# A change to a kernel

A Trainium2 kernel in Tile. Each change is traced through the code before it is run; then its result is given, and at the end why.

## The inputs

From the reference program:

~~~python
D_MODEL = 1024
BATCH = 1
SEQ = 1024
DEPTH = 1
CTX_LEN = 256
GRID_W = 64
D_MIX = D_MODEL
W_A = D_MIX // 4
W_B = D_MIX // 4
W_C = D_MIX // 4
W_D = D_MIX - W_A - W_B - W_C
MLSTM_HEADS = 4
MLSTM_HD = W_A // MLSTM_HEADS
MLSTM_CHUNK = 64
SGU_GROUPS = 4
SGU_GD = W_B // SGU_GROUPS
SGU_CHUNK = 128
CONV_WIDTH = 31
CONV_PAD = CONV_WIDTH // 2
S5_P = 16
S5_GROUPS = W_D // S5_P
S5_N = 64
D_FF = -(-8 * D_MODEL // (3 * 256)) * 256
ALPHA = (2 * DEPTH) ** 0.25
BETA = (8 * DEPTH) ** -0.25
LN_EPS = 1e-5
OFF_B = 4 * W_A + 4 * MLSTM_HEADS
OFF_C = OFF_B + 2 * W_B
OFF_D = OFF_C + 2 * W_C
P_IN = OFF_D + W_D
_first_inputs = first_inputs
_narrow_inputs = first_inputs
CHUNK = 64
Q_BLOCK = 128
PLE_DIM = 256
EPS = 1e-6
ROPE_THETA = 500000.0
RET_HEADS = 8
RET_DK = 64
RET_DV = 64
RET_THETA = 10000.0
RET_W = RET_HEADS * RET_DV
DSA_HEADS = 8
DSA_HEAD_DIM = 64
DSA_ROPE = DSA_HEAD_DIM // 4
DSA_NOPE = DSA_HEAD_DIM - DSA_ROPE
DSA_LATENT = 128
DSA_VDIM = 64
TOPK_MAX = 256
def setup_inputs(seed=0):
    out = dict(first_inputs(seed))
    for name, value in second_inputs(seed + 1).items():
        if name != "x":
            out[name + "_2"] = value
    return out
def setup_inputs(seed=0):
    import zlib
    import numpy as np
    out = dict(_drawn_inputs(seed))
    spreads = {}
    factors = {'s5_glu_b': 8.0,
     'norm_mix_2': 7.404,
     'ret_norm_2': 8.0,
     'kv_norm_2': 8.0,
     'w_uk_2': 5.832,
     'norm_ple_2': 64.0,
     'p_2': 3.643,
     'w_ple_gate_2': 5.474,
     'w_ple_proj_2': 3.646}
    for name, (base, spread) in spreads.items():
        noise = np.random.default_rng([zlib.crc32(name.encode()), seed]).standard_normal(out[name].shape)
        drawn = base * np.exp(spread * noise) if base else spread * noise
        out[name] = jnp.asarray(drawn.astype(out[name].dtype))
    for name, factor in factors.items():
        out[name] = (out[name] * factor).astype(out[name].dtype)
    return out
~~~

## The kernel

This version passes the check below. Parts that the changes do not touch are left out, as marked.

~~~python
import heapq
import math
import numpy as np
from contextlib import ExitStack
from itertools import chain
import concourse.bass as bass
import concourse.tile as tile
from concourse import mybir
F32 = mybir.dt.float32
F32R = mybir.dt.float32r
I32 = mybir.dt.int32
AF = mybir.ActivationFunctionType
# ... lines 13 to 19 left out
DFF = 2816
# ... lines 21 to 59 left out
def dap(t, off, ap):
    return bass.AP(tensor=t.tensor, offset=t.offset + off, ap=ap)
def pipe(items, background=None):
    items = iter(items)
    open_ = []
    more = True
    while more or open_:
        g = next(items, None)
        if g is None:
            more = False
        else:
            open_.append(g)
        open_ = [g for g in open_ if next(g, None) is not None]
        if background is not None:
            background()
def steps(n):
    for _ in range(n):
        yield 1
def rounds(items, dt):
    items = iter(items)
    open_ = []
    more = True
    while more or open_:
        g = next(items, None)
        if g is None:
            more = False
        else:
            open_.append(g)
        open_ = [g for g in open_ if next(g, None) is not None]
        yield dt
def merge(*streams):
    h = [(t, i, g) for i, (t, g) in enumerate(streams)]
    heapq.heapify(h)
    while h:
        t, i, g = heapq.heappop(h)
        dt = next(g, None)
        if dt is not None:
            heapq.heappush(h, (t + dt, i, g))
# ... lines 98 to 104 stand in the diff
        self.sm = es.enter_context(tc.tile_pool(name="sm", bufs=4))
        self.mm = es.enter_context(tc.tile_pool(name="mm", bufs=4, space=PSUM))
# ... lines 107 to 112 stand in the diff
        if len(shape) == 2:
            return t
        nm = "abcd"[:len(shape) - 1]
        return t.rearrange(f"p ({' '.join(nm)}) -> p {' '.join(nm)}", **dict(zip(nm, shape[1:])))
    def wpage(self, name, dt=F32R, shape=[128, 1024]):
        return self.page(name, dt, shape)
    def ctile(self, shape, name, dt=F32):
        return self.const.tile(shape, dt, name=name)
    def colvec(self, dst, src, off, n):
        self.nc.sync.dma_start(dst, dap(src, off, [[1, 128], [128, n // 128]]))
# ... lines 123 to 125 left out
    def bcast(self, dst, src, off, n):
        self.nc.sync.dma_start(dst, dap(src, off, [[0, 128], [1, n]]))
    def wload(self, src_ap, shape, scale=None):
        raw = self.raw(shape)
        self.nc.sync.dma_start(raw, src_ap)
        hi = self.wpage("whi", shape=shape)
        lo = self.wpage("wlo", shape=shape)
        self.split(hi, lo, raw, scale)
        return hi, lo
    def raw(self, shape=[128, 1024]):
        return self.view(self.rp.tile([128, 1024], F32, name="raw", tag="raw"), shape)
    def split(self, hi, lo, raw, scale=None):
        nc = self.nc
        if scale is None:
            nc.scalar.activation(hi, raw, AF.Copy)
            nc.vector.tensor_tensor(lo, raw, hi, op=ALU.subtract)
        else:
            nc.scalar.activation(hi, raw, AF.Copy, scale=scale)
            nc.vector.scalar_tensor_tensor(lo, raw, scale, hi, op0=ALU.mult, op1=ALU.subtract)
    def gemm(self, ps, pairs):
        nc = self.nc
        n = len(pairs)
        for k, ((ah, al), (bh, bl)) in enumerate(pairs):
            nc.tensor.matmul(ps, ah, bh, start=k == 0, stop=False)
            nc.tensor.matmul(ps, ah, bl, start=False, stop=False)
            nc.tensor.matmul(ps, al, bh, start=False, stop=k == n - 1)
    def gemm_steps(self, ps, pairs, c, first=False):
        nc = self.nc
        n = len(pairs)
        for k, ((ah, al), (bh, bl)) in enumerate(pairs):
            if k % c == 0 and not (first and k == 0):
                yield 1
            nc.tensor.matmul(ps, ah, bh, start=k == 0, stop=False)
            nc.tensor.matmul(ps, ah, bl, start=False, stop=False)
            nc.tensor.matmul(ps, al, bh, start=False, stop=k == n - 1)
# ... lines 161 to 168 left out
    def ln_stats(self, v):
        nc = self.nc
        W = v.shape[1]
        n = -(-W // 512)
        st = self.sm.tile([128, n, 6], F32, name="ln_st")
        for i in range(n):
            nc.vector.bn_stats(st[:, i, :], v[:, i * (W // n):(i + 1) * (W // n)])
        mv = self.sm.tile([128, 2], F32, name="ln_mv")
        nc.vector.bn_aggr(mv, st)
# ... lines 178 to 197 left out
def wo_load(k, w_out, wo):
    nc, page = k.nc, k.page
    mn = k.col('mlstm_norm_w')
    for kk in range(8):
        raw = k.raw()
        nc.sync.dma_start(raw, dap(w_out, kk * 131072, [[1024, 128], [1, 1024]]))
        hl = page("whi", F32R), page("wlo", F32R)
        k.split(*hl, raw, mn[:, kk:kk + 1] if kk < 2 else None)
        wo.append(hl)
        yield 4
class Front:
    def __init__(self, k, y_s, mod_s, x, wo, w_fi, have, act, res, res2):
        self.k, self.y_s, self.mod_s, self.x, self.wo, self.w_fi, self.have, self.act, self.res, self.res2 = k, y_s, mod_s, x, wo, w_fi, have, act, res, res2
        self.B, self.acc, self.hf = {n: [] for n in ('11', '21', '22', 't1', 't2', 't3', 't4')}, {}, []
    def setup(self):
# ... lines 213 to 216 left out
        self.s1, self.t1 = s1, t1 = cols[:, 2], cols[:, 3]
        nc.vector.scalar_tensor_tensor(s1, cols[:, 0], 1.0, k.col('ln1_w'), op0=ALU.add, op1=ALU.mult)
        nc.vector.scalar_tensor_tensor(t1, cols[:, 0], 1.0, k.col('ln1_b'), op0=ALU.add, op1=ALU.mult)
        nc.vector.tensor_add(t1, t1, cols[:, 1])
        self.g1b = k.page("g1b")
        k.bcast(self.g1b, mod_s, 2048, 1024)
    def items(self):
        while len(self.wo) < 8 or not self.have.issuperset(('mod', 'sgu', 'conv', 's5', ('y', 3))):
            yield iter(())
        self.setup()
        for t in YT:
            while ('y', t) not in self.have:
                yield iter(())
            yield self.tile_in(t)
        for _ in range(WF):
            yield iter(())
        self.ffn = Ffn(self.k, self.B, self.w_fi, self.act)
        yield self.ffn.first()
    def tile_in(self, t):
        k, nc, page, wo = self.k, self.k.nc, self.k.page, self.wo
# ... lines 237 to 241 left out
        for g in range(2):
            pt = k.ax.tile([128, 512], F32, name="ax")
# ... lines 244 to 246 left out
            nc.vector.tensor_tensor(yl[:, g * 512:g * 512 + 512], pt, yh[:, g * 512:g * 512 + 512], op=ALU.subtract)
# ... lines 248 to 250 left out
        for _ in range(WA):
            yield 1
        for g in range(2):
            ps = k.mm.tile([128, 512], F32, name="mm")
            cs = slice(g * 512, g * 512 + 512)
            pairs = [((yh[:, i * 128:i * 128 + 128], yl[:, i * 128:i * 128 + 128]), (wo[i][0][:, cs], wo[i][1][:, cs])) for i in range(8)]
            if t == YT[-1]:
                yield from k.gemm_steps(ps, pairs, GS, g == 0)
            else:
                k.gemm(ps, pairs)
# ... lines 261 to 263 left out
        for _ in range(WB):
# ... lines 265 to 277 left out
        pt = k.ax.tile([128, 512], F32, name="ax")
# ... lines 279 to 281 left out
    def low_half(self):
        k, nc, page, s1, t1 = self.k, self.k.nc, self.k.page, self.s1, self.t1
        for i in range(8):
            if i and i % HC == 0:
                yield 1
            if i % 2 == 0:
                ph = [page(f"h{c}{i}", F32R, [128, 2, 512]) for c in "hl"]
                hf = page(f"hf{i}", shape=[128, 2, 512])
            hi, lo, f = ph[0][:, i % 2], ph[1][:, i % 2], hf[:, i % 2]
            pt = self.turned(0, i)
            nc.scalar.activation(hi, pt, AF.Identity, scale=s1[:, i:i + 1], bias=t1[:, i:i + 1])
            if i in HTA:
                nc.scalar.activation(f, pt, AF.Identity, scale=s1[:, i:i + 1], bias=t1[:, i:i + 1])
            else:
                nc.vector.tensor_scalar(f, pt, s1[:, i:i + 1], t1[:, i:i + 1], op0=ALU.mult, op1=ALU.add)
            (nc.vector if i % 2 else nc.gpsimd).tensor_tensor(lo, f, hi, op=ALU.subtract)
            self.B['11' if i < 4 else '21'].append((hi, lo))
            self.hf.append(f)
    def high_half(self):
        k, nc, page, s1, t1, hf, B = self.k, self.k.nc, self.k.page, self.s1, self.t1, self.hf, self.B
        fs, sp = [], {}
        def split(n, i, x):
            if i % 2 == 0:
                sp[n] = [page(f"{n}{c}{i}", F32R, [128, 2, 512]) for c in "hl"]
            hi, lo = (x[:, i % 2] for x in sp[n])
            nc.scalar.activation(hi, x, AF.Copy)
            nc.vector.tensor_tensor(lo, x, hi, op=ALU.subtract)
            B[n].append((hi, lo))
        for i in range(4):
            if i:
                yield 1
            f = page(f"hg{i}", shape=[128, 2, 512])
            fs.append(f)
            for q in range(2):
                c = slice(i + 4 * q, i + 4 * q + 1)
                nc.scalar.activation(f[:, q], self.turned(1, i + 4 * q), AF.Identity, scale=s1[:, c], bias=t1[:, c])
            nc.vector.tensor_tensor(hf[i], f[:, 0], hf[i], op=ALU.subtract)
            split('t1', i, hf[i])
# ... lines 320 to 371 stand in the diff
        return ps
    def one(self, j):
        k, nc = self.k, self.k.nc
        self.o[j] = e = k.page("fe", shape=[128, 2, 512])
        nc.scalar.activation(e[:, 1], self.prod(j, '11', '11', k.mm), AF.Copy)
        yield 1
        nc.vector.tensor_tensor(e[:, 0], self.prod(j, '12', '21', k.mm), e[:, 1], op=ALU.add)
        nc.scalar.activation(e[:, 0], e[:, 0], AF.Silu)
# ... lines 380 to 388 stand in the diff
        nc.vector.tensor_tensor(e[:, 1], self.prod(j, 's4', '22', k.ax), u[:, 1], op=ALU.add)
        nc.scalar.activation(e[:, 1], e[:, 1], AF.Silu)
        yield 1
        ps = self.prod(j, 's3', 't3', k.ax)
        nc.vector.tensor_tensor(u[:, 1], ps, u[:, 1], op=ALU.add)
        nc.vector.tensor_tensor(u[:, 0], ps, u[:, 0], op=ALU.add)
        nc.vector.tensor_tensor(e[:, 1], u[:, 1], e[:, 1], op=ALU.mult)
    def four(self, j):
        k, nc = self.k, self.k.nc
        e, u = self.o.pop(j)
        nc.vector.tensor_tensor(u[:, 0], self.prod(j, '22', 't4', k.mm), u[:, 0], op=ALU.add)
        nc.vector.tensor_tensor(e[:, 0], u[:, 0], e[:, 0], op=ALU.mult)
        e = e.rearrange("p a b -> p (a b)")
# ... lines 402 to 442 stand in the diff
    nc, page, acc, res, res2, act = k.nc, k.page, {}, front.res, front.res2, front.act
    front.acc.clear()
    keep, g2 = front.ffn.keep, []
    def residual():
        aw, ab = page("aw"), page("ab")
        for p, w in ((aw, ln1_w), (ab, ln1_b)):
            k.bcast(p, w, 0, 1024)
            nc.gpsimd.tensor_scalar(p, p, ALPHA, None, op0=ALU.mult)
        yield 1
# ... lines 452 to 499 stand in the diff
            pass
        acts, wf = nxt
# ... lines 502 to 509 stand in the diff
            b2b = page("b2b")
            k.bcast(b2b, ln2_b, 0, 1024)
            pre_sink()
        else:
            ahead = load(FBLOCKS[n + 1])
            nxt = next(ahead)
        def item(t):
            v = acc[t]
# ... lines 518 to 520 left out
                ps = k.ax.tile([128, 512], F32, name="ax")
                k.gemm(ps, [((a[0][:, ts], a[1][:, ts]), (w[0][:, cs], w[1][:, cs])) for a, w in zip(acts, wf)])
                nc.vector.tensor_tensor(v[:, cs], ps, v[:, cs], op=ALU.add)
            if last:
# ... lines 525 to 532 left out
                (nc.vector if t in B2D else nc.gpsimd).tensor_tensor(v, v, b2b, op=ALU.add)
                nc.sync.dma_start(dap(x2_s, t * 131072, [[1024, 128], [1, 1024]]), v)
                yield from steps(BB)
                yield from sink(t, v, xT)
        items = (item(t) for t in range(8))
        if last:
            pipe(chain(items, after()), background)
        else:
# ... lines 541 to 548 stand in the diff
MAGIC = 12582912.0
TWO_PI = 2.0 * math.pi
def pi_split(scale):
    v = TWO_PI * scale
    e = math.floor(math.log2(v))
    q = 2.0 ** (e - 7)
    c1 = math.floor(v / q) * q
    q2 = 2.0 ** (e - 16)
# ... lines 557 to 572 left out
def host_c():
    f = np.float32
    S, H = 1024, 8
# ... lines 576 to 592 left out
class StageC:
    def __init__(self, k, es, out, I, S):
        self.out, self.done, self.x3, self.yT, self.bg, self.bgr = out, set(), {}, {}, None, 0
# ... lines 596 to 602 left out
    def begin(self):
# ... lines 604 to 607 left out
        self.sc = {}
        for ts in ((3,), (4, 2), (5, 1), (6, 0), (7,)):
            p = k.page(f"score{ts[0]}")
            o = 0
            for t in ts:
                self.sc[t] = p[:, o:o + 128 * (t + 1)]
# ... lines 614 to 642 left out
        eng2.tensor_tensor(ov, a, b, op=ALU.add)
    def load_w0(self):
        self.w0, self.w0l = self.wblock_start(0)
        for _ in range(NW0):
            next(self.w0l)
    def presplit(self):
        k, nc, w = self.k, self.k.nc, self.I['w_in']
        for b, (c0, n) in enumerate(WBLOCKS):
# ... lines 651 to 668 stand in the diff
        k, I = self.k, self.I
        return (I['w_out'], k.col('ret_norm_2'), 4), (I['w_gate'], k.col('norm_ple_2'), 8)
    def wlate_at(self, m, kk, i):
        return dap(self.S['wlp'], ((m * 2 + i) * 8 + kk) * 131072, [[1024, 128], [1, 1024]])
    def wsplit_at(self, b, kk, i, n):
        return dap(self.S['wsp'], (i * 28 + b * 4 + kk // 2) * 131072, [[1024, 128], [1, 2 * n]])
    def wblock_start(self, b):
        out = []
        return out, self.wblock_load(b, out)
    def wblock_load(self, b, out):
        k, nc, n = self.k, self.k.nc, WBLOCKS[b][1]
        for kk in range(0, 8, 2):
            hl = [k.wpage(nm, shape=[128, 2, n]) for nm in ("whi", "wlo")]
            for i, x in enumerate(hl):
                nc.sync.dma_start(x.rearrange("p a b -> p (a b)").bitcast(F32), self.wsplit_at(b, kk, i, n))
            for j in range(2):
                out.append((hl[0][:, j], hl[1][:, j]))
# ... lines 686 to 704 left out
    def transposed(self, x, sb=None):
# ... lines 706 to 708 left out
        for g in range(2):
            pt = k.ax.tile([128, 4, 128], F32, name="ax")
            for i in range(4):
                nc.tensor.transpose(pt[:, i], x[:, g * 512 + i * 128:g * 512 + i * 128 + 128], k.ident)
            if sb is not None:
# ... lines 714 to 721 left out
            nc.vector.tensor_tensor(l[:, g * 4:g * 4 + 4], pt, h[:, g * 4:g * 4 + 4], op=ALU.subtract)
# ... lines 723 to 725 left out
        ps = k.mm.tile([128, n], F32, name="mm")
# ... lines 727 to 729 left out
    def block0(self, t):
        k, nc = self.k, self.k.nc
        for _ in self.w0l:
            pass
        ps = self.proj(t, self.w0, 440)
        B = k.page("b0")
        b, sq, scr = B[:, :440], B[:, 440:568], B[:, 696:1024]
        ikd = B[:, 568:696].rearrange("p (a b) -> p a b", a=4)
        nc.scalar.activation(b, ps, AF.Copy, scale=self.rr[:, t:t + 1])
# ... lines 739 to 741 left out
        nc.scalar.activation(sq, b[:, :128], AF.Square, accum_out=ms)
# ... lines 743 to 756 left out
        pt = k.ax.tile([128, 3, 128], F32, name="ax")
# ... lines 758 to 763 left out
        nc.vector.tensor_tensor(pe[32:48, ts], pt[:16, 1], pe[0:16, ts], op=ALU.subtract)
        ks = self.ks
        nc.scalar.activation(ks[:, ts], pt[:, 2], AF.Copy)
        for q in (32, 96):
            nc.vector.tensor_tensor(ks[q:q + 32, ts], pt[q:q + 32, 2], ks[q:q + 32, ts], op=ALU.subtract)
        if t < 2:
            return
        for g in range(2):
            pq = k.ax.tile([128, 4, 128], F32, name="ax")
# ... lines 773 to 776 left out
            nc.vector.tensor_tensor(qs[64:, gs], pq[64:], qs[64:, gs], op=ALU.subtract)
        yield from steps(BF)
        w = 128 * (t + 1)
        sc = self.sc[t]
        rel = k.page("rel", F32, [128, 2, 512])
        for s0 in range(0, w, 512):
            s1 = min(w, s0 + 512)
            for h in range(8):
                ps = k.ax.tile([128, 512], F32, name="ax")
                nc.tensor.matmul(ps[:, :s1 - s0], qs[:, h], ks[:, s0:s1], start=True, stop=True)
                re = rel[:, h % 2, :s1 - s0]
                nc.scalar.activation(re, ps[:, :s1 - s0], AF.Relu, scale=32.0 ** -0.5)
                if h == 0:
                    nc.vector.tensor_scalar(sc[:, s0:s1], re, wi[:, 0:1], None, op0=ALU.mult)
                else:
                    nc.vector.scalar_tensor_tensor(sc[:, s0:s1], re, wi[:, h:h + 1], sc[:, s0:s1], op0=ALU.mult, op1=ALU.add)
        nc.vector.memset(sc[:64, w - 64:], -1.0e38)
# ... lines 794 to 796 left out
    def search(self):
        k, nc = self.k, self.k.nc
        n_sel = 256
        for t in range(2):
            nc.gpsimd.memset(self.sc[t], 0.0)
            nc.gpsimd.memset(self.sc[t][:64, t * 128 + 64:], BIG)
# ... lines 803 to 807 left out
        for j, t in enumerate(tl):
# ... lines 809 to 813 left out
        def count(cand, cnt):
            for j, t in enumerate(tl):
                x = self.sc[t]
# ... lines 817 to 847 left out
    def masks(self):
        k, nc, n_sel, th = self.k, self.k.nc, 256, self.th
        for j, t in enumerate(range(2, 8)):
            x = self.sc[t]
# ... lines 852 to 876 left out
            nc.vector.scalar_tensor_tensor(x, a[:, :w], OFF, x, op0=ALU.mult, op1=ALU.subtract)
            self.done.add(('mask', t))
            yield 1
    def blocks(self):
        defs = [self.dsa_q, self.dsa_g]
        defs += [lambda W, pr=pr: self.retention_pair(pr, W) for pr in range(4)]
        W, ld = self.W0
        for i, f in enumerate(defs):
            for _ in ld:
                pass
# ... lines 887 to 890 left out
            for t, it in enumerate(f(cur)):
                yield it
                if t == PRE and i + 1 < len(defs):
                    W, ld = self.wblock_start(i + 2)
                    next(ld)
                    next(ld)
# ... lines 897 to 915 left out
    def retention_pair(self, pr, W):
# ... lines 917 to 922 left out
        def item(t):
            ps = self.proj(t, W, 512)
            A = k.page("rA")
            qk = A[:, :256].rearrange("p (h d) -> p h d", h=4)
            v = A[:, 768:896]
            kz = A[:, 896:1024].rearrange("p (h d) -> p h d", h=2)
            qt = A[:, 256:512].rearrange("p (a s) -> p a s", a=2)
            ptm = A[:, 512:768].rearrange("p (a s) -> p a s", a=2)
            self.rotary(qk, ps[:, :256].rearrange("p (h d) -> p h d", h=4), t, 4, 0, 32, A[:, 256:768], nc.gpsimd)
# ... lines 932 to 944 left out
            for h in range(2):
                hs = slice(h * 64, h * 64 + 64)
                st = k.ax.tile([128, 128], F32, name="ax")
                nc.tensor.matmul(st, qt[hs, 1], qt[hs, 0], start=True, stop=True)
                nc.vector.tensor_tensor(ptm[:, h], st, dm[:, h], op=ALU.mult)
            yield 1
            po = k.ax.tile([128, 2, 64], F32, name="ax")
# ... lines 952 to 956 left out
            if t < 7:
                pn = k.ax.tile([128, 128], F32, name="ax")
                nc.tensor.matmul(pn, A[:, 896:1024], v, start=True, stop=True)
# ... lines 960 to 965 left out
        def last():
            yield from item(7)
            if pr == 3:
                self.wl = self.weights()
                for _ in range(NWL):
# ... lines 971 to 973 left out
        yield last()
    def retention_finish(self, pr, o, sg):
# ... lines 976 to 980 left out
        nc.vector.tensor_tensor(ov, ov, mu[:, :, None].to_broadcast([128, 16, 64]), op=ALU.subtract)
        yield 1
        sq = k.page("rsq")
        nc.scalar.activation(sq, o, AF.Square)
        va = k.sm.tile([128, 16], F32, name="gva", bufs=2)
        nc.vector.tensor_reduce(va, sq.rearrange("p (n d) -> p n d", d=64), axis=AX.X, op=ALU.add)
# ... lines 987 to 991 left out
    def dsa_q(self, W):
        k, nc = self.k, self.k.nc
        r8 = self.r8
        def item(t):
            ps = self.proj(t, W, 512)
            A = k.page("dq")
            q = A[:, :512].rearrange("p (a b) -> p a b", a=8)
            nc.scalar.activation(q.rearrange("p a b -> p (a b)"), ps, AF.Copy, scale=r8[:, t:t + 1])
            self.rotary(q[:, :, :16], q[:, :, :16], t, 8, 32, 8, A[:, 512:], nc.gpsimd)
# ... lines 1001 to 1012 left out
    def keys(self):
# ... lines 1014 to 1016 left out
        def prep():
# ... lines 1018 to 1021 left out
            rv = k.raw([128, 512])
# ... lines 1023 to 1027 left out
            k.split(*X['u'], ue)
            vp = k.page("vhl", dt=F32R)
            X['v'] = vp[:, :512], vp[:, 512:]
            k.split(*X['v'], rv)
            X['c'] = k.page("cTh", dt=F32R), k.page("cTl", dt=F32R)
            k.split(*X['c'], self.cT)
        def key(h):
# ... lines 1035 to 1037 left out
            for g in range(2):
# ... lines 1039 to 1042 left out
                nc.vector.tensor_tensor(K_[64:, gs], ps[64:], K_[64:, gs], op=ALU.subtract)
            nc.sync.dma_start(K_[0:16].bitcast(F32), self.peT[0:16].bitcast(F32))
            nc.sync.dma_start(K_[64:80].bitcast(F32), self.peT[32:48].bitcast(F32))
            self.KS.append(K_)
        def value(t):
# ... lines 1048 to 1050 left out
            for j in range(2):
# ... lines 1052 to 1055 left out
                self.V.append(vp[:, j])
# ... lines 1057 to 1061 left out
    def queries(self, t):
# ... lines 1063 to 1073 left out
        for g in range(2):
            pq = k.ax.tile([128, 4, 128], F32, name="ax")
# ... lines 1076 to 1079 left out
            nc.vector.tensor_tensor(ql[:, gs], pq, qh[:, gs], op=ALU.subtract)
        yield dg, qh, ql
    def attention(self):
# ... lines 1083 to 1087 left out
        for t in range(8):
            while t >= 2 and ('mask', t) not in self.done:
# ... lines 1090 to 1093 left out
            for h in range(8):
# ... lines 1095 to 1099 left out
                for _ in range(LW.count(h) if t == 0 else LOADS.get((t, h), 0)):
# ... lines 1101 to 1106 left out
        for _ in wl:
            pass
# ... lines 1109 to 1114 left out
    def weights(self):
        k, nc = self.k, self.k.nc
        self.wo, self.wg = [], []
        for m, dst in enumerate((self.wo, self.wg)):
            for kk in range(8):
                hl = k.wpage("whi"), k.wpage("wlo")
                for i, x in enumerate(hl):
                    nc.sync.dma_start(x.bitcast(F32), self.wlate_at(m, kk, i))
                dst.append(hl)
                yield None
    def out_part(self, t, src, w0, base, dst):
        k, nc = self.k, self.k.nc
        while src == 'dsa' and (src, t) not in self.done:
# ... lines 1128 to 1130 left out
        if src == 'ret':
            y = k.page("yo", shape=[128, 512])
            nc.sync.dma_start(y, dap(self.S[src], t * 65536, [[512, 128], [1, 512]]))
        for _ in range(OA):
            yield 1
        if src == 'ret':
            hl = k.page("yohl", F32R, [128, 2, 4, 128])
            pt = k.ax.tile([128, 4, 128], F32, name="ax")
            for i in range(4):
                nc.tensor.transpose(pt[:, i], y[:, i * 128:i * 128 + 128], k.ident)
            nc.scalar.activation(hl[:, 0], pt, AF.Copy)
            nc.vector.tensor_tensor(hl[:, 1], pt, hl[:, 0], op=ALU.subtract)
            for _ in range(OB):
                yield 1
        else:
            hl = self.yT.pop(t)
        while len(self.wo) < w0 + 4:
            yield 1
        for g in range(2):
            cs = slice(g * 512, g * 512 + 512)
            ps = k.mm.tile([128, 512], F32, name="mm")
            k.gemm(ps, [((hl[:, 0, i], hl[:, 1, i]), (self.wo[w0 + i][0][:, cs], self.wo[w0 + i][1][:, cs])) for i in range(4)])
            nc.vector.tensor_tensor(x[:, cs], ps, x[:, cs], op=ALU.add)
        if dst == 'x3' and t >= KEEP:
            self.x3[t] = x
        else:
            nc.sync.dma_start(dap(self.S[dst], t * 131072, [[1024, 128], [1, 1024]]), x)
        self.done.add((dst, t))
# ... lines 1159 to 1162 left out
    def head(self, t, h, dg, qh, ql, den, po, pts):
# ... lines 1164 to 1168 left out
        for c in range(nch):
# ... lines 1170 to 1174 left out
            nc.vector.tensor_tensor_reduce(L[:, s], ps[:, :n], self.sc[t][:, s], 1.0, 3.0e38 if c == 0 else mx[:, 0:1],
                                           op0=ALU.add, op1=ALU.min, accum_out=mx[:, c:c + 1])
        nc.scalar.activation(L[:, :w], L[:, :w], AF.Exp, scale=-1.0, bias=mx[:, nch - 1:nch], accum_out=den[:, h:h + 1])
        for _ in range(HA if t < 4 else HB):
# ... lines 1179 to 1182 left out
            pt = k.ax.tile([128, 4, 128], F32, name="ax")
# ... lines 1184 to 1191 left out
        pts.append(PT)
        if h % AVB < AVB - 1:
            return
        if h == AVB - 1:
            po.append(k.ax.tile([128, 4, 128], F32, name="ax"))
# ... lines 1197 to 1202 left out
        if h == 7:
# ... lines 1204 to 1209 left out
            gt = k.ax.tile([128, 4, 128], F32, name="ax")
# ... lines 1211 to 1215 left out
            hl = k.page("yohl", F32R, [128, 2, 4, 128])
            nc.scalar.activation(hl[:, 0], gT, AF.Copy)
            nc.vector.tensor_tensor(hl[:, 1], gT, hl[:, 0], op=ALU.subtract)
            self.yT[t] = hl
            self.done.add(('dsa', t))
    def final(self, t):
        k, nc, wg, out = self.k, self.k.nc, self.wg, self.out
        while ('x3', t) not in self.done:
# ... lines 1224 to 1258 left out
    def background(self):
# ... lines 1260 to 1262 left out
        if self.bg is not None:
            for _ in range(self.bgn):
                next(self.bg, None)
class StageA:
    def __init__(self, k, I, S):
        self.k, self.I, self.S = k, I, S
    def ple_load(self):
        k, nc, I = self.k, self.k.nc, self.I
        self.wple = [k.wload(dap(I['w_ple'], kk * 131072, [[1024, 128], [1, 1024]]), [128, 1024]) for kk in range(2)]
        self.pT = [k.wload(dap(I['p_t'], kk * 131072, [[1024, 128], [1, 1024]]), [128, 1024]) for kk in range(2)]
    def ple(self, t):
        k, nc, W, P = self.k, self.k.nc, self.wple, self.pT
# ... lines 1275 to 1293 left out
        for kk in range(0, 8, 2):
# ... lines 1295 to 1301 left out
        for kk in range(8):
# ... lines 1303 to 1305 left out
        pt = k.ax.tile([128, 4, 2], F32, name="ax")
# ... lines 1307 to 1329 left out
                ps = k.ax.tile([128, 512], F32, name="ax")
# ... lines 1331 to 1355 left out
        nc.scalar.activation(hi, pt, AF.Identity, scale=s, bias=b)
# ... lines 1357 to 1376 left out
    def wz(self, ranges, out, ahead=False):
# ... lines 1378 to 1380 left out
        ld = []
        for kk in range(0, 8, c):
            m = min(c, 8 - kk)
            raw = k.raw([128, m, w])
# ... lines 1385 to 1396 left out
    def wsplit(self, raw, m, w, out):
        k = self.k
        hi = k.wpage("whi", shape=[128, m, w])
        lo = k.wpage("wlo", shape=[128, m, w])
        k.split(hi, lo, raw)
        out += [(hi[:, j], lo[:, j]) for j in range(m)]
    def z_blocks(self):
# ... lines 1404 to 1409 left out
        W = []
        ld = self.wz(blocks[0][1], W, True)
        yield next(ld)
        for i, (f, _) in enumerate(blocks):
# ... lines 1414 to 1418 left out
            ld = self.wz(blocks[i + 1][1], W) if i + 1 < len(blocks) else iter(())
# ... lines 1420 to 1424 left out
    def za(self, t, W, c0, n, ps=None):
# ... lines 1426 to 1438 left out
        ps = k.mm.tile([128, 512], F32, name="mm")
# ... lines 1440 to 1464 left out
        for hf in range(2):
# ... lines 1466 to 1477 left out
        for hf in range(2):
# ... lines 1479 to 1487 left out
    def z_conv(self, c, W):
        k, nc = self.k, self.k.nc
        for t in range(0, 8, 2):
# ... lines 1491 to 1495 left out
            G = k.page("csg", shape=[128, 2, 256])
# ... lines 1497 to 1502 left out
    def z_g(self, W):
# ... lines 1504 to 1506 left out
        R = self.R = k.page("mrows")
        gz = R[:, 0:160].rearrange("p (t c) -> p t c", t=10)
        GI, GF = R[:, 256:384], R[:, 384:512]
# ... lines 1510 to 1557 left out
    def gates(self, GI, GF):
        k, nc, S = self.k, self.k.nc, self.S
        R = self.R
        B = k.page("mrow2")
        pt = k.ax.tile([128, 2, 128], F32, name="ax")
# ... lines 1563 to 1565 left out
        g, cm, G, sc = B[:, 512:640], B[:, 640:768], B[:, 768:896], B[:, 896:1024]
# ... lines 1567 to 1572 left out
        lo, hi = slice(0, 64), slice(64, 128)
# ... lines 1574 to 1582 left out
        pr = k.ax.tile([128, 2, 128], F32, name="ax")
# ... lines 1584 to 1598 left out
        one = k.ident[0:1, 0:1]
        pc = k.ax.tile([128, 512], F32, name="ax")
# ... lines 1601 to 1614 left out
        nc.vector.tensor_tensor(sc, b, G, op=ALU.add)
        nc.vector.tensor_scalar(sc, sc, -88.0, None, op0=ALU.max)
        nc.scalar.activation(ep, sc, AF.Exp, scale=-1.0)
        nc.scalar.activation(ew, g, AF.Exp, bias=mc[:, 2:3])
        pt = k.ax.tile([128, 4, 128], F32, name="ax")
# ... lines 1620 to 1631 left out
    def mlstm_step(self, j, d):
# ... lines 1633 to 1652 left out
            pk = k.ax.tile([128, 2, 128], F32, name="ax")
# ... lines 1654 to 1658 left out
        if j >= 2:
            Dr = D.rearrange("p (c r) t -> p r c t", r=2)
            st = [k.mm.tile([128, 2, 128], F32, name="mm") for _ in range(2)]
# ... lines 1662 to 1669 left out
            pi = k.ax.tile([128, 260], F32, name="ax")
            for c in range(2):
                nc.tensor.matmul(pi[:, c * 130:c * 130 + 130], self.qT[c][:, ts], ct[d][:, c], start=True, stop=True)
        if j < 9:
            pu = k.ax.tile([128, 2, 256], F32, name="ax")
            for c in range(2):
                nc.tensor.matmul(pu[:, c, :130], ke[:, c * 128:c * 128 + 128], v[:, c * 130:c * 130 + 130], start=True, stop=True)
            for c in range(2):
                for r in range(2):
                    hs, es = slice(r * 64, r * 64 + 64), slice(r * 65, r * 65 + 65)
                    nc.vector.scalar_tensor_tensor(ct[d][hs, c, es], ct[d][hs, c, es], self.dk[hs, d, j, c:c + 1], pu[hs, c, es], op0=ALU.mult, op1=ALU.add)
        if j >= 2:
            pn = k.ax.tile([128, 260], F32, name="ax")
# ... lines 1683 to 1697 left out
    def mlstm_read(self, n):
        k, nc, S = self.k, self.k.nc, self.S
        st = 7 - 2 * n
        A = k.page("mra", shape=[128, 2, 2, 256])
        B = k.page("mrb", shape=[128, 2, 2, 256])
        for d in range(2):
            nc.sync.dma_start(A[:, d], dap(S['h'], d * 262144 + n * 32768, [[256, 128], [32768 * st, 2], [1, 256]]))
        so, sq = B[:, 0], B[:, 1]
# ... lines 1706 to 1727 left out
            ps = k.ax.tile([128, 4, 64], F32, name="ax")
# ... lines 1729 to 1732 left out
    def conv(self):
# ... lines 1734 to 1750 left out
                pt = k.ax.tile([128, 4, 128], F32, name="ax")
# ... lines 1752 to 1758 left out
            ps = k.ax.tile([128, 4, 128], F32, name="ax")
# ... lines 1760 to 1770 left out
        for hf in range(2):
            v = y[hf]
            st = k.sm.tile([128, 4, 6], F32, name="cst", bufs=2)
# ... lines 1774 to 1790 left out
    def s5_setup(self):
# ... lines 1792 to 1850 left out
        ur, ui, l2, fr, fi, w1 = col(), col(), col(), col(), col(), col()
# ... lines 1852 to 1858 left out
        V.tensor_tensor(fr, ur, are, op=ALU.mult)
        V.tensor_tensor(w1, ui, aim, op=ALU.mult)
        V.tensor_tensor(fr, fr, w1, op=ALU.add)
        V.tensor_tensor(fr, fr, l2, op=ALU.mult)
# ... lines 1863 to 1896 left out
        lo, hi = slice(0, 64), slice(64, 128)
# ... lines 1898 to 1901 left out
        pt = k.ax.tile([128, 2, 2, 128], F32, name="ax")
# ... lines 1903 to 1911 left out
        def outer(dst, qd, w, v, neg):
# ... lines 1913 to 1916 left out
            t1, t2 = [T0[:, i * 512:i * 512 + 512].rearrange("p (g t q) -> p g t q", g=4, t=8) for i in range(2)]
            t3, t4 = [T1[:, i * 512:i * 512 + 512].rearrange("p (g t q) -> p g t q", g=4, t=8) for i in range(2)]
# ... lines 1919 to 1936 left out
        sq = S['seq']
        V.tensor_scalar(ncim, cv[1], -1.0, None, op0=ALU.mult)
        pk0 = k.ax.tile([128, 16, 16], F32, name="ax")
# ... lines 1940 to 1951 left out
            pk = k.ax.tile([128, 4, 128], F32, name="ax")
# ... lines 1953 to 1974 left out
                pt = k.ax.tile([128, 4, 128], F32, name="ax")
# ... lines 1976 to 1991 left out
        TT = [x_.rearrange("p (g l) -> p g l", g=16) for x_ in (T0, T1, T2, T3)]
        def emul(o, a, n):
            b = [qp[i][:, :, None].to_broadcast([128, 16, n]) for i in range(2)]
            t1, t2, t3, t4 = [x_[:, :, :n] for x_ in TT]
# ... lines 1996 to 2007 left out
        es = S['s5e']
# ... lines 2009 to 2032 left out
                pl = k.ax.tile([128, 4, 128], F32, name="ax")
                pc = k.ax.tile([128, 4, 32], F32, name="ax")
# ... lines 2035 to 2044 left out
    def s5_groups(self):
        k, nc, S = self.k, self.k.nc, self.S
        py, T = {}, {}
        def load(n):
            q, hf = divmod(n, 2)
            if hf == 0:
                T[q] = k.page("s5T", shape=[128, 848])
                nc.sync.dma_start(T[q], dap(S['seq'], q * 960, [[16, 8], [3840, 16], [1, 848]]))
            LO = k.page("s5LO", shape=[128, 2, 2, 2, 128])
            nc.sync.dma_start(LO.rearrange("p a i g c -> p (a i g c)"), dap(S['s5lo'], (q * 2 + hf) * 131072, [[1024, 128], [1, 1024]]))
            E = k.page("s5E", shape=[128, 2, 2, 192])
            nc.sync.dma_start(E.rearrange("p g i x -> p (g i x)"), dap(S['s5e'], (q * 4 + hf * 2) * 384, [[6144, 128], [1, 768]]))
            return LO, E
        ahead = load(0)
        for n in range(8):
            q, hf = divmod(n, 2)
            LO, E = ahead
            for g2 in range(2):
                g = hf * 2 + g2
                if g2 and n < 7:
                    ahead = load(n + 1)
                yield self.s5_group(q, g, LO[:, 0, :, g2], LO[:, 1, :, g2], T[q][:, g * 240:g * 240 + 128], E[:, g2], py)
    def s5_group(self, q, g, L, O, T, e, py):
        k, nc = self.k, self.k.nc
        u = self.su[q][:, g]
        pv = k.ax.tile([128, 2, 192], F32, name="ax")
        for i in range(2):
            nc.tensor.matmul(pv[:, i], L[:, i], u, start=True, stop=True)
        A = k.page("s5A")
        R = A[:, 0:768].rearrange("p (a i x) -> p a i x", a=2, i=2)
# ... lines 2075 to 2080 left out
        lo, hi = slice(0, 64), slice(64, 128)
# ... lines 2082 to 2086 left out
        sp, d = R[:, :, 1, 32:160], R[:, :, 0, 32:160]
# ... lines 2088 to 2101 left out
        if g == 3:
            pv4 = p.rearrange("p g (t q) -> p g t q", t=8)
            for hf in range(2):
                dst = self.yd[hf][:, :, q * 64:q * 64 + 64].rearrange("p t (g q) -> p g t q", g=4)
                nc.scalar.activation(dst, pv4[:, :, hf * 4:hf * 4 + 4], AF.Gelu_apprx_tanh)
    def s5_glu(self):
# ... lines 2108 to 2113 left out
        def item(hf, tt):
            pt = k.ax.tile([128, 2, 2, 128], F32, name="ax")
# ... lines 2116 to 2118 left out
            G = k.page("glt")
# ... lines 2120 to 2132 left out
        yield from rounds((item(hf, tt) for hf in range(2) for tt in (0, 2)), GR)
# ... lines 2134 to 2162 left out
        yield from rounds((self.ple(t) for t in range(8)), 3)
# ... lines 2164 to 2178 left out
        self.hi, self.lo = [], []
# ... lines 2180 to 2219 left out
def program(tc, I, out):
    with ExitStack() as es:
# ... lines 2222 to 2224 left out
        S = {n: dr.tile(s, F32, name="scr_" + n) for n, s in dict(
# ... lines 2226 to 2252 left out
~~~

## The check

Each version is built for the chip and then run in the instruction-level simulator with its race detector on. The run must end, and the outputs must be finite and agree with the reference within bounds. A version can fail by a data race, a semaphore race, a deadlock, NaN or inf, wrong values, a read of memory that it has not written, or a refusal by the build. The simulator fills memory that was never written with NaN and refuses most reads of bytes that still belong to an earlier tile. Tile gives a tile its slot at its first write; tiles of one tag take their slots in the order in which the code first writes them, while other ready work may be reordered; a deadlock over slots is found when the kernel is built. The race detector takes semaphore waits and drains, with what follows from them, as order. Queue order serves between TensorE's matmuls and transposes, except in the row-tile case below; on another engine it does not order a compute instruction's write after an earlier compute instruction's read, whatever the distance. It also counts as data races, when nothing orders them, two engines on one PSUM bank and 32-partition quadrant, reads included; two matmuls from different row tiles of one tiling mode into one bank and quadrant; and two Pool instructions in which different Q7 cores both read or both write the same 16 partitions, the cores being counted from each operand's start partition. A wait on an engine's compute instruction covers its earlier compute instructions. Most reads of SBUF or PSUM bytes last written under another tensor's name are refused, padding included.

## Change 1, to the kernel above

~~~diff
--- before.py
+++ after.py
@@ -98,7 +98,7 @@
 class K:
     def __init__(self, tc, es):
         self.tc, self.nc = tc, tc.nc
-        self.es = es
+        self.es, self.puts = es, []
         self.const = es.enter_context(tc.tile_pool(name="const", bufs=1))
         self.rp = es.enter_context(tc.tile_pool(name="rp", bufs=NR))
         self.qp = es.enter_context(tc.tile_pool(name="qp", bufs=NQ))
@@ -107,6 +107,12 @@
         self.ax = es.enter_context(tc.tile_pool(name="ax", bufs=4, space=PSUM))
     def page(self, name, dt=F32, shape=[128, 1024]):
         return self.view(self.qp.tile([128, 1024], dt, name=name, tag="q"), shape)
+    def put(self, *pairs):
+        self.puts += pairs
+    def tick(self):
+        for dst, src in self.puts:
+            self.nc.sync.dma_start(dst, src)
+        self.puts = []
     def view(self, t, shape):
         n = math.prod(shape[1:])
         t = t[:shape[0], :n]
@@ -320,52 +326,54 @@
             nc.vector.tensor_tensor(hf[i], f[:, 1], hf[i], op=ALU.subtract)
             split('t2', i, hf[i])
         for i in range(4):
-            nc.gpsimd.tensor_tensor(hf[i + 4], hf[i + 4], hf[i], op=ALU.subtract)
-            split('t4', i, hf[i + 4])
-        for i in range(4):
             yield 1
             split('22', i, fs[i][:, 1])
         for i in range(4):
-            yield 1
             nc.gpsimd.tensor_tensor(fs[i][:, 0], fs[i][:, 1], fs[i][:, 0], op=ALU.subtract)
+        for i in range(4):
+            yield 1
             split('t3', i, fs[i][:, 0])
+        for i in range(4):
+            nc.gpsimd.tensor_tensor(hf[i + 4], hf[i + 4], hf[i], op=ALU.subtract)
+        for i in range(4):
+            yield 1
+            split('t4', i, hf[i + 4])
         hf.clear()
 class Ffn:
     def __init__(self, k, B, w_fi, act):
-        self.k, self.B, self.w_fi, self.act, self.w, self.o, self.keep = k, B, w_fi, act, {}, {}, {}
-    def load(self, j):
-        k, nc = self.k, self.k.nc
-        raw = []
-        for i in range(2):
-            r = k.raw([128, 8, 128])
-            nc.sync.dma_start(r, dap(self.w_fi, (i * (DFF // 128) + j) * 131072, [[1024, 128], [128, 8], [1, 128]]))
-            raw.append(r)
-        (a11, a12), (a21, a22) = [(r[:, 0:4], r[:, 4:8]) for r in raw]
-        self.w[j] = w = {}
-        def split(n, x):
-            p = k.wpage("fw", shape=[128, 2, 4, 128])
-            k.split(p[:, 0], p[:, 1], x)
-            w[n] = p[:, 0], p[:, 1]
-        split('11', a11)
-        split('12', a12)
-        yield 1
+        self.k, self.B, self.w_fi, self.act, self.w, self.o, self.keep, self.raw = k, B, w_fi, act, {}, {}, {}, {}
+    def fetch(self, j, i, page=None):
+        nc = self.k.nc
+        r = self.raw[j, i] = (page or self.k.raw)(*(() if page is None else ("fr",)), shape=[128, 8, 128])
+        nc.sync.dma_start(r, dap(self.w_fi, (i * (DFF // 128) + j) * 131072, [[1024, 128], [128, 8], [1, 128]]))
+    def split(self, j, n, x):
+        p = self.k.wpage("fw", shape=[128, 2, 4, 128])
+        self.k.split(p[:, 0], p[:, 1], x)
+        self.w[j, n] = p[:, 0], p[:, 1]
+    def gates(self, j):
+        r = self.raw[j, 0]
+        self.split(j, '11', r[:, 0:4])
+        self.split(j, '12', r[:, 4:8])
+    def sums(self, j):
+        k, nc = self.k, self.k.nc
+        (a11, a12), (a21, a22) = [(r[:, 0:4], r[:, 4:8]) for r in (self.raw.pop((j, 0)), self.raw.pop((j, 1)))]
         sp = k.page("fsa", shape=[128, 2, 4, 128])
         sq = k.page("fsb", shape=[128, 2, 4, 128])
         nc.gpsimd.tensor_tensor(sp[:, 0], a21, a22, op=ALU.add)
         nc.gpsimd.tensor_tensor(sp[:, 1], sp[:, 0], a11, op=ALU.subtract)
-        split('s1', sp[:, 0])
-        split('s2', sp[:, 1])
-        yield 1
+        nc.gpsimd.tensor_tensor(sq[:, 1], a11, a21, op=ALU.subtract)
         nc.gpsimd.tensor_tensor(sq[:, 0], a12, sp[:, 1], op=ALU.subtract)
-        nc.gpsimd.tensor_tensor(sq[:, 1], a11, a21, op=ALU.subtract)
-        split('s4', sq[:, 0])
-        yield 1
-        split('s3', sq[:, 1])
-        split('22', a22)
+        self.split(j, 's1', sp[:, 0])
+        self.split(j, 's2', sp[:, 1])
+        yield 1
+        self.split(j, 's3', sq[:, 1])
+        self.split(j, '22', a22)
+        yield 1
+        self.split(j, 's4', sq[:, 0])
     def prod(self, j, a, b, pool):
         k, nc = self.k, self.k.nc
         ps = pool.tile([128, 512], F32, name="mm" if pool is k.mm else "ax")
-        a, B = self.w[j].pop(a), self.B[b]
+        a, B = self.w.pop((j, a)), self.B[b]
         k.gemm(ps, [((a[0][:, i], a[1][:, i]), B[i]) for i in range(4)])
         if j == DFF // 128 - 1:
             B.clear()
@@ -380,9 +388,10 @@
     def two(self, j):
         k, nc = self.k, self.k.nc
         e, u = self.o[j] = self.o[j], k.page("fu", shape=[128, 2, 512])
+        ps = self.prod(j, 's1', 't1', k.ax)
+        yield 1
         nc.vector.tensor_tensor(u[:, 0], self.prod(j, 's2', 't2', k.ax), e[:, 1], op=ALU.add)
-        yield 1
-        nc.vector.tensor_tensor(u[:, 1], self.prod(j, 's1', 't1', k.ax), u[:, 0], op=ALU.add)
+        nc.vector.tensor_tensor(u[:, 1], ps, u[:, 0], op=ALU.add)
     def three(self, j):
         k, nc = self.k, self.k.nc
         e, u = self.o[j]
@@ -402,41 +411,55 @@
         if j in KEPT:
             self.keep[j] = e
         else:
-            nc.sync.dma_start(dap(self.act, j * 131072, [[1024, 128], [1, 1024]]), e)
-        del self.w[j]
+            k.put((dap(self.act, j * 131072, [[1024, 128], [1, 1024]]), e))
     def first(self):
-        self.ld = [self.load(0), self.load(1), self.load(2)]
-        next(self.ld[0])
-        next(self.ld[1])
-        yield 1
+        for j in range(AHEAD):
+            self.fetch(j, 0, self.k.page)
+        self.fetch(0, 1, self.k.page)
+        yield 1
+        self.gates(0)
+        self.gates(1)
         while len(self.B['21']) < 4:
             yield 1
-        for j in range(2):
+        sums = self.sums(0)
+        for j in range(AHEAD):
             yield from self.one(j)
-            yield 1
-            for _ in self.ld[j]:
-                pass
+            if j + 2 < AHEAD:
+                self.gates(j + 2)
+            else:
+                next(sums, None)
+            yield 1
+        for _ in sums:
+            yield 1
+        self.fetch(1, 1, self.k.page)
     def rest(self):
         n = DFF // 128
-        ld = self.ld[2]
         for j in range(n):
+            nxt, new = j + 1 < n, AHEAD <= j + 1 < n
+            if new:
+                self.gates(j + 1)
+            sums = self.sums(j + 1) if nxt else iter(())
             for _ in self.two(j):
-                next(ld, None)
+                pass
+            next(sums, None)
             yield j, 0
             if j:
                 self.four(j - 1)
-            next(ld, None)
+            next(sums, None)
+            yield j, 1
             for _ in self.three(j):
-                next(ld, None)
-            for _ in ld:
                 pass
-            ld = self.load(j + 3) if j + 3 < n else iter(())
-            next(ld, None)
-            if j + 2 < n:
-                for _ in self.one(j + 2):
+            next(sums, None)
+            yield j, 2
+            for i in range(2):
+                if j + 2 < n and (j + 2, i) not in self.raw:
+                    self.fetch(j + 2, i)
+            if new:
+                for _ in self.one(j + 1):
                     pass
-            yield j, 1
+            yield j, 3
         self.four(n - 1)
+AHEAD = 3
 KEPT = (19, 20, 21)
 FBLOCKS = ((19, 20), (21, 0, 1), (2, 3, 4), (5, 6, 7), (8, 9, 10), (11, 12, 13), (14, 15, 16), (17, 18))
 def stage_b(k, front, mod_s, ln1_w, ln1_b, w_fo, ln2_w, ln2_b, x2_s, sink, early, pre_sink, after, background, spare):
@@ -452,48 +475,54 @@
         for t in range(8):
             r = page("resid")
             nc.sync.dma_start(r, dap(res, t * 131072, [[1024, 128], [1, 1024]]))
+            yield 1
             nc.vector.tensor_tensor(r, r, aw, op=ALU.mult)
             nc.gpsimd.tensor_tensor(r, r, ab, op=ALU.add)
-            nc.sync.dma_start(dap(res2, t * 131072, [[1024, 128], [1, 1024]]), r)
+            k.put((dap(res2, t * 131072, [[1024, 128], [1, 1024]]), r))
             yield 1
     def load(blk):
-        A, W = [], []
+        A, W, last = [], [], None
+        def done():
+            m, j, raw = last
+            if m:
+                nc.gpsimd.tensor_tensor(raw, raw, g2[0], op=ALU.mult)
+            hl = (page("whi", F32R), page("wlo", F32R)) if m else (page("ah", F32R), page("al", F32R))
+            k.split(*hl, raw)
+            (W if m else A).append(hl)
         yield A, W
         for j in blk:
-            if j in keep:
-                e = keep.pop(j)
-                hl = page("ah", F32R), page("al", F32R)
-                k.split(*hl, e)
-                A.append(hl)
-            else:
-                A.append(k.wload(dap(act, j * 131072, [[1024, 128], [1, 1024]]), [128, 1024]))
-            yield 1
-            raw = k.raw()
-            nc.sync.dma_start(raw, dap(w_fo, j * 131072, [[1024, 128], [1, 1024]]))
-            nc.gpsimd.tensor_tensor(raw, raw, g2[0], op=ALU.mult)
-            hl = page("whi", F32R), page("wlo", F32R)
-            k.split(*hl, raw)
-            W.append(hl)
-            yield 1
+            for m in range(2):
+                if j in keep and not m:
+                    hl = page("ah", F32R), page("al", F32R)
+                    k.split(*hl, keep.pop(j))
+                    A.append(hl)
+                    continue
+                raw = k.raw()
+                nc.sync.dma_start(raw, dap((act, w_fo)[m], j * 131072, [[1024, 128], [1, 1024]]))
+                if last is not None:
+                    done()
+                last = m, j, raw
+                yield 1
+        done()
     rs = residual()
     ahead = load(FBLOCKS[0])
     for j, st in front.ffn.rest():
-        if st == 0 and 2 <= j < 18:
-            for _ in range(1 + j % 2):
-                next(spare, None)
-        if st == 1 and j >= 2:
+        k.tick()
+        if 2 <= j < 21 and (st < 2 or j % 2):
+            next(spare, None)
+        if 1 <= j < 19 and st in (0, 2):
             next(rs, None)
         if (j, st) == (18, 1):
             g2.append(page("g2b"))
             k.bcast(g2[0], mod_s, 5120, 1024)
-        if (j, st) == (19, 1):
-            for t in range(8):
+        if (j, st) == (20, 3):
+            nxt = next(ahead)
+        if (j, st) in ((20, 3), (21, 0), (21, 1)):
+            next(ahead, None)
+        if j == 21 and st < 2:
+            for t in range(st * 4, st * 4 + 4):
                 acc[t] = page(f"acc{t}")
                 nc.sync.dma_start(acc[t], dap(res2, t * 131072, [[1024, 128], [1, 1024]]))
-        if (j, st) == (21, 0):
-            nxt = next(ahead)
-            next(ahead)
-            next(ahead)
     for n, blk in enumerate(FBLOCKS):
         last = n == len(FBLOCKS) - 1
         for _ in ahead:
@@ -502,8 +531,10 @@
         if n == 5:
             early()
         if last:
+            k.tick()
             for _ in spare:
-                pass
+                k.tick()
+            k.tick()
             w2c = k.col('ln2_w'), k.col('ln2_b')
             w2b = page("w2b")
             k.bcast(w2b, ln2_w, 0, 1024)
@@ -541,8 +572,9 @@
             for t in range(8):
                 for _ in next(items):
                     pass
+                k.tick()
                 next(ahead, None)
-                if t % 3 == 1:
+                if t % 3:
                     next(spare, None)
 BIG = 1.0e30
 OFF = 2.0 ** 100
@@ -651,18 +683,21 @@
             for kk in range(0, 8, 2):
                 raw = k.raw([128, 2, n])
                 nc.sync.dma_start(raw, dap(w, kk * 128 * 3512 + c0, [[3512, 128], [128 * 3512, 2], [1, n]]))
+                yield None
                 hi = k.wpage("phi", shape=[128, 2, n])
                 lo = k.wpage("plo", shape=[128, 2, n])
                 for j in range(2):
                     k.split(hi[:, j], lo[:, j], raw[:, j], self.nm[:, kk + j:kk + j + 1])
-                for i, x in enumerate((hi, lo)):
-                    nc.sync.dma_start(self.wsplit_at(b, kk, i, n), x.rearrange("p a b -> p (a b)").bitcast(F32))
+                k.put(*((self.wsplit_at(b, kk, i, n), x.rearrange("p a b -> p (a b)").bitcast(F32)) for i, x in enumerate((hi, lo))))
                 yield None
         for m, (w, sc, n) in enumerate(self.late):
             for kk in range(8):
-                hl = k.wload(dap(w, kk * 131072, [[1024, 128], [1, 1024]]), [128, 1024], sc[:, kk:kk + 1] if kk < n else None)
-                for i, x in enumerate(hl):
-                    nc.sync.dma_start(self.wlate_at(m, kk, i), x.bitcast(F32))
+                raw = k.raw()
+                nc.sync.dma_start(raw, dap(w, kk * 131072, [[1024, 128], [1, 1024]]))
+                yield None
+                hl = k.wpage("phi"), k.wpage("plo")
+                k.split(*hl, raw, sc[:, kk:kk + 1] if kk < n else None)
+                k.put(*((self.wlate_at(m, kk, i), x.bitcast(F32)) for i, x in enumerate(hl)))
                 yield None
     @property
     def late(self):
~~~

### Trace

1. The diff, in its order.
- `K`: a list `puts`, `put` queues (dst, src) pairs, and `tick` issues them as sync DMAs.
- `high_half`: the order of the splits becomes '22', 't3', 't4' (tag "q" pages, Pool subtracts, ACT and DVE splits).
- `Ffn`: `load` becomes `fetch`, `split`, `gates`, `sums`. Weights are keyed `(j, n)`. `two` computes 's1' first and holds an `ax` PSUM tile over a yield. `four` queues the `act` store. `first` and `rest` are reordered, and `rest` now yields st 0 to 3.
- `stage_b`: `residual` gets an extra yield and queues its `res2` store. `load` defers the split of each raw tile by one step. Its triggers move to (20,3), (21,0), (21,1), and the `acc` loads move to (21,0) and (21,1).
- The last block and the item loop call `k.tick()`. `spare` is advanced more often.
- `presplit`: deferred splits and queued stores, with "phi"/"plo" pages for the late weights.

2. `tick`: can a queued store be lost, or come after its reader? `stage_b` calls `k.tick()` at each yield of `rest`, after each item of the blocks before the last, and three ways around the drain of `spare` in the last block. Between `next(spare)` and the next tick a page stays live, because its DMA is traced later. Tile releases a tile after all its accessors, so the bytes are kept. Whether the longer lifetimes fit depends on NQ and NR, which are in left-out lines, so no slot total can be formed.

3. `high_half`: do the values survive the new order? 't3' reads `fs[i][:, 0]` after '22' has read `fs[i][:, 1]`, and the Pool subtract writes only half 0. 't4' reads `hf[i + 4]` and `hf[i]`. After the 't1'/'t2' loop nothing writes `hf[i]`, and `hf[i + 4]` changes only here. Each `B[n]` still gets four entries, i = 0 to 3 in order. The operands are SBUF pages, which Pool may access. Closed.

4. `Ffn` keys, first trips. `first` fetches (0,0), (1,0), (2,0), (0,1), and runs gates(0) and gates(1). In its loop j=0 runs gates(2); j=1 and j=2 advance sums(0); the rest of sums(0) is drained; then (1,1) is fetched. `rest`, j=0: sums(1) pops (1,0) and (1,1), both present. At its end (2,1) is missing and is fetched, while (2,0) is present. j=1: sums(2) has both, and (3,0) and (3,1) are fetched. j=2: `new` is true for 3, gates(3) reads (3,0), and one(3) follows. No key is missing.

5. Middle trip, j=10. gates(11) runs, sums(11) makes s1/s2 after `two(10)`, s3/'22' after `four(9)`, and s4 after `three(10)`. All exist before `two(11)` and `three(11)`. In `sums`, `sq[:, 1]` = a11−a21 and `sq[:, 0]` = a12−sp[:,1], the same formulas as before. Last trip, j=21: `nxt` is false and `iter(())` serves. `B.clear()` at j=21 follows each list's only use for that j, since one(21) runs at the end of j=20 and nothing later uses '11' or '21'. Values close.

6. `two`: does holding `ps` risk the `ax` banks? Both callers drain `two` with `pass`, so at most two of four `ax` tiles are live there. The 's1' product is added to u[:,0] afterwards, as before. Closed.

7. `residual`: are all eight `res2` rows stored before the `acc` loads? The generator needs 1 + 16 = 17 advances. `1 <= j < 19 and st in (0, 2)` gives 36. The last put falls at j=9, is ticked at the next yield, and `acc` reads at j=21. The order through the DRAM tile is Tile's to keep. Closed.

8. `act` rows: j=18 is computed by `four(18)` within j=19 after (19,0), and ticked at (19,1). Its reader is block 7, far later. Rows 19, 20, 21 never go to `act`: `if j in KEPT: self.keep[j] = e`, else `k.put(...)`.

9. `load(FBLOCKS[0])` with block (19, 20): is `keep` filled whenever it is tested? At (20,3) `nxt = next(ahead)` returns A, W, and the following `next(ahead)` enters j=19, m=0. `four(19)` ran in trip 20 after `yield j, 0`, so 19 is in `keep` and is popped. m=1 fetches w_fo row 19 and yields.

10. At (21,0), `next(ahead, None)` goes on to j=20, m=0 and tests `if j in keep and not m`. When is keep[20] set? In `rest`, trip 21 runs `two(21)`, `next(sums, None)`, `yield j, 0`, and only after resumption `if j: self.four(j - 1)`, that is `four(20)`. The body for (21,0) runs while the generator is suspended at that yield, so `keep` is then empty. The test is false.

11. The branch falls through to `raw = k.raw()` and `nc.sync.dma_start(raw, dap((act, w_fo)[m], j * 131072, ...))` with m=0, j=20: a load of `act` row 20, elements 2621440 to 2752511. By step 8 the printed writers store only rows 0 to 18. The allocation of `act` is left out; whether it has such a row or not, no printed line wrote those bytes. At (21,1) `done()` splits this raw page into A[1], which enters the gemm for all eight token tiles. The old code advanced `ahead` only twice at (21,0), both within j=19, and so reached j=20 after `four(20)`.

12. Could a later line mend it? keep[20] is set afterwards, but nothing pops it, since no other block holds 20. For block 1, keep[21] is set by `four(21)` before the block loop, so row 21 is sound.

13. `presplit`: each generator advance either loads raw or splits and queues, and `wsplit_at`/`wlate_at` are unchanged. `for _ in spare: k.tick()` plus the following tick issues every store before `pre_sink()`. Closed.

14. Ranking: the load of `act` row 20 is certain on every schedule, because Python trace order fixes it. A slot shortage from longer lifetimes stays possible but unshown. The forecast is a read of scratch memory never written, whose NaN would otherwise reach the accumulators.

Verdict before the run: it reads memory that it has not written, or goes out of bounds (chance of passing: 4 in 100).

### Result

The version produced NaN or inf.

~~~text
NonfiniteError: scr_act_102 has 131072 nan elements, 100%
~~~

## Trying a fix

Steps 10 and 11 found this: the 131072 NaN elements of `scr_act_102` are one row, row 20, loaded at (21, 0) before `four(20)`. A repair must advance `ahead` after that call: (21, 1) and (21, 2) keep the early load and the page.

~~~diff
--- before.py
+++ after.py
@@ -518,5 +518,5 @@
         if (j, st) == (20, 3):
             nxt = next(ahead)
-        if (j, st) in ((20, 3), (21, 0), (21, 1)):
+        if (j, st) in ((20, 3), (21, 1), (21, 2)):
             next(ahead, None)
         if j == 21 and st < 2:
~~~

At (21, 1) `keep[20]` exists, so its page is popped and split, and only `w_fo` row 20 is loaded; (21, 2) finishes that row. `keep[21]` is still set before block 1. At most two raw tiles of `load` are live, as before, beside one of `presplit`. The new order asks for `ah`, `al` between the two `acc` groups, when `B` is already partly cleared. A slot deadlock or a hidden race remains possible, but looks unlikely. Chance of passing: 85 in 100.

The patched version passed the check.

The pass confirms the cause and shows that the longer page lives fit the slots; it says nothing of other orders, and the patched version was not run on a chip. The patch cures the fault. In trace order, the split of `w_fo` row 19 moves from (21, 0) to (21, 1). The code shows another place: moving `self.four(j - 1)` ahead of `yield j, 0`, which no run tested.

## Why change 1 failed

The rule is the code's own trace order: a Python dict test is decided when its generator is advanced, and no later assignment alters the load already traced. Before the change, the three `next` calls at (21, 0) stopped inside j=19, and row 20 was reached only after `rest` had ended, with `keep[20]` set. By the code a chip would be harmed too: it would multiply stale scratch bytes and never use the computed row 20 (not run).

The trace in hindsight. The cause was forecast rightly, and the NaN was foreseen in step 14, but the class named was a read of unwritten memory or out of bounds, while the run was reported as NaN or inf. Steps 9 to 11 decided it. The result settles step 11's doubt whether `act` has such a row.

False, step 6: "Both callers drain `two`"; one call is printed, in `rest`. False, step 11: "advanced `ahead` only twice at (21,0)"; the removed lines call `next(ahead)` three times there, the last still inside j=19, so the conclusion holds. Step 2 left the slot sums open, since NQ and NR are left out; the pass of the patched version covers them for its own order.

To carry over. When a prefetch generator chooses between a kept tile and a scratch row by testing a Python dict, check at each moved trigger whether the producer's line has been traced before that `next`, counting the generator's yields by hand.
